# One decoder block: two FFNs, retention, sliding-window and cross attention

A Trainium2 kernel in Tile, and a series of changes to it. Each change is traced through the code, then its result is given.

The kernel is a list of `Unit` objects, each a matrix product whose weights stream through `wpool` in 4 KiB-per-partition steps on the SyncE queue. Weights and activations are split into high and low F32R parts, and `three` accumulates three TensorE products per tile in PSUM. After each step `clock[0]` advances by one, and `later` queues the work between products (norms, rotary embedding, attention, transposes) for a given clock, so the order of tracing is fixed in Python. `cross` transposes 32 by 32 blocks on VectorE and sends the result through a DRAM box and back into `z`. Activation tiles share the 13 `blk` and 7 `t2k` slots of the `work` pool, and the dependencies recorded between traced instructions order the engines.

## The inputs

The reference program's inputs, by name, type and shape:

~~~text
x: float32 [1, 256, 2048]
mem: float32 [1, 256, 2048]
ffn1_norm: float32 [1, 2048]
ffn1_w_gate: float32 [1, 2048, 5632]
ffn1_w_up: float32 [1, 2048, 5632]
ffn1_w_down: float32 [1, 5632, 2048]
mix_norm: float32 [1, 2048]
w_in: float32 [1, 2048, 5376]
ret_gn_gain: float32 [1, 1024]
swa_sinks: float32 [1, 16]
w_out: float32 [1, 2048, 2048]
xa_norm: float32 [1, 2048]
mem_norm: float32 [1, 2048]
xa_wq: float32 [1, 2048, 2048]
xa_wkv: float32 [1, 2048, 4096]
xa_wo: float32 [1, 2048, 2048]
ffn2_norm: float32 [1, 2048]
ffn2_w_gate: float32 [1, 2048, 5632]
ffn2_w_up: float32 [1, 2048, 5632]
ffn2_w_down: float32 [1, 5632, 2048]
final_norm: float32 [2048]
~~~

## The kernel

This version passes the check below.

~~~python
import math
from contextlib import ExitStack
import numpy as np
import concourse.bass as bass
import concourse.tile as tile
from concourse import mybir
from concourse.masks import make_identity
from concourse._compat import with_exitstack
F32 = mybir.dt.float32
F32R = mybir.dt.float32r
AF = mybir.ActivationFunctionType
ALU = mybir.AluOpType
AX = mybir.AxisListType
P = 128
S = 256
D = 2048
DFF = 5632
KD = D // P
RH = 8
SH = 16
EPS = 1e-6
NEG = -3.0e38
C_COSR, C_SINR, C_COSS, C_SINS, C_MASK, C_END = 0, 256, 512, 640, 768, 1024
G_FFN1, G_MIX, G_XA, G_MEM, G_FFN2, G_GN = 0, 16, 32, 48, 64, 80
LOOKAHEAD = 3
AHEAD = 4
TAIL = 4
WARM = 9
FIRST = 16
TURN = 6
SWA_EVERY = 5
@with_exitstack
def decoder_block(ctx: ExitStack, tc: tile.TileContext, a: dict, out: bass.AP):
    nc = tc.nc
    const = ctx.enter_context(tc.tile_pool(name="const", bufs=1))
    wpool = ctx.enter_context(tc.tile_pool(name="wpool", bufs=4))
    work = ctx.enter_context(tc.tile_pool(name="work", bufs=1))
    small = ctx.enter_context(tc.tile_pool(name="small", bufs=8))
    dram = ctx.enter_context(tc.tile_pool(name="dram", bufs=4, space=bass.MemoryType.DRAM))
    ps_acc = ctx.enter_context(tc.tile_pool(name="ps_acc", bufs=2, space=bass.MemoryType.PSUM))
    ps_tmp = ctx.enter_context(tc.tile_pool(name="ps_tmp", bufs=4, space=bass.MemoryType.PSUM))
    uid = [0]
    def nm(s):
        uid[0] += 1
        return f"{s}_{uid[0]}"
    def blk(dt=F32R):
        return work.tile([P, 4, 2, S], dt, tag="blk", name=nm("blk"), bufs=13)
    def t2k(dt=F32):
        return work.tile([P, 512], dt, tag="t2k", name=nm("t2k"), bufs=7)
    def tmp_ps(dt=F32):
        return ps_tmp.tile([P, 512], dt, tag="tmp", name=nm("tmp"))
    def sm(n, tag="sm"):
        return small.tile([P, n], F32, tag=tag, name=nm(tag))
    def copy(dst, src, **kw):
        return nc.scalar.activation(dst, src, AF.Copy, **kw)
    def halves(hi, lo, src):
        copy(hi, src)
        nc.vector.tensor_tensor(lo, src, hi, ALU.subtract)
    hT = [const.tile([P, 4, S], F32, tag=f"h{b}", name=f"h{b}") for b in range(4)]
    gains = const.tile([P, 88], F32, tag="gains", name="gains")
    ident = const.tile([P, P], F32, tag="ident", name="ident")
    ctab = const.tile([P, C_END], F32, tag="ctab", name="ctab")
    sinks = const.tile([P, SH], F32, tag="sinks", name="sinks")
    mhalf = const.tile([P, 4], F32, tag="mhalf", name="mhalf")
    nc.scalar.dma_start(hT[0][:, :1, :], a["x"][:P, :1, :])
    nc.scalar.dma_start(gains, a["gains"])
    make_identity(nc, ident)
    nc.vector.memset(mhalf, -0.5)
    ones = const.tile([P, 1], F32, tag="ones", name="ones")
    nc.vector.memset(ones, 1.0)
    warm = tmp_ps()
    for _ in range(WARM):
        nc.tensor.matmul(warm[:, :P], ident, ident, start=True, stop=True)
    st = {}
    units = []
    tasks = []
    clock = [0]
    def later(delay, fn):
        tasks.append((clock[0] + delay, len(tasks), fn))
    def when(ready, delay, fn):
        def attempt():
            if ready():
                fn()
            else:
                later(1, attempt)
        later(delay, attempt)
    def order(after, ins):
        tc.add_manual_dep(
            ins, after.name,
            mybir.DependencyInfo(mybir.DependencyClass.NoSync, mybir.DependencyReason.DATA),
            reason="program order",
        )
    anchored = (mybir.EngineType.PE, mybir.EngineType.Activation, mybir.EngineType.DVE)
    seen = [0, {}]
    def look():
        known = nc.cur_bb.bb.instructions
        for ins in known[seen[0] :]:
            seen[1][ins.engine] = ins
        seen[0] = len(known)
        return dict(seen[1])
    def run(x):
        tasks.remove(x)
        last = look()
        at = seen[0]
        x[2]()
        for ins in nc.cur_bb.bb.instructions[at:]:
            if ins.engine in anchored and ins.engine in last:
                order(last[ins.engine], ins)
    def run_due():
        while True:
            due = [x for x in tasks if x[0] <= clock[0]]
            if not due:
                return
            run(min(due, key=lambda x: (x[0], x[1])))
    def run_until(ready):
        while not ready():
            run(min(tasks, key=lambda x: (x[0], x[1])))
    class Unit:
        def __init__(self, w, index, n, lhs, done, blocks, per_half=False, pair=False):
            self.w, self.n, self.lhs, self.done = w[2 * index : 2 * index + 2] if pair else w[index], n, lhs, done
            self.blocks, self.per_half, self.pair = list(blocks), per_half, pair
            self.then = None
            units.append(self)
        def steps(self):
            per = 1024 // self.n
            out = [
                (self, b, range(i * per, (i + 1) * per), b if self.pair else b * (4 // per) + i)
                for b in self.blocks
                for i in range(4 // per)
            ]
            return [x + (i == 0, i == len(out) - 1) for i, x in enumerate(out)]
    def together():
        units[-2].then = units[-1]
    def all_steps():
        out = []
        rest = list(units)
        while rest:
            u = rest.pop(0)
            x = u.steps()
            if u.then is None:
                out += x
            else:
                y = rest.pop(0).steps()
                nx, ny = (sum(z[1] == s[-1][1] for z in s) for s in (x, y))
                out += x[:-nx] + y[:-ny] + x[-nx:] + y[-ny:]
        return out
    def load(w, piece, count):
        wf = wpool.tile([P, 2, 1024], F32, tag="wf", name=nm("wf"), bufs=3)
        nc.sync.dma_start(wf[:, :count, :], w[piece : piece + count].rearrange("c p n -> p c n"))
        return [wf[:, i, :] for i in range(count)]
    def load_pair(w, piece):
        wf = wpool.tile([P, 2, 1024], F32, tag="wf", name=nm("wf"), bufs=3)
        nc.sync.dma_start(wf, w[:, piece].rearrange("f p n -> p f n"))
        v = wf.rearrange("p f (k n) -> p k f n", n=S)
        return [v[:, 2 * i : 2 * i + 2] for i in range(2)]
    def split(wf, n, parts, after=None):
        wh, wl = (wpool.tile([P, 1024], F32R, tag=x, name=nm(x)) for x in ("wh", "wl"))
        if len(wf.shape) == 4:
            dst = [x.rearrange("p (k f n) -> p k f n", k=2, f=2) for x in (wh, wl)]
            for i in range(parts):
                ks = slice(i * 2 // parts, (i + 1) * 2 // parts)
                halves(dst[0][:, ks], dst[1][:, ks], wf[:, ks])
                if after is not None:
                    after(i)
        else:
            for i in range(parts):
                cs = slice(i * 1024 // parts, (i + 1) * 1024 // parts)
                halves(wh[:, cs], wl[:, cs], wf[:, cs])
        return [x.rearrange("p (k n) -> p k n", n=n) for x in (wh, wl)]
    def pin(engines=None):
        prev = {}
        for ins in nc.cur_bb.bb.instructions:
            if engines is not None and ins.engine not in engines:
                continue
            if ins.engine in prev:
                order(prev[ins.engine], ins)
            prev[ins.engine] = ins
    def run_stream():
        steps = all_steps()
        steps[:FIRST] = [x for y in zip(steps[: FIRST // 2], steps[FIRST // 2 : FIRST]) for x in y]
        loaded = []
        for i in range(0, FIRST, 4):
            if i == 0:
                both, dst = [], []
                for u, _, _, piece, _, _ in steps[:2]:
                    wf = wpool.tile([P, 2, 1024], F32, tag="wf", name=nm("wf"), bufs=3)
                    v = wf.rearrange("p f (k n) -> p k f n", n=S)
                    dst.append(wf)
                    both.append([v[:, 2 * j : 2 * j + 2] for j in range(2)])
                src = [x[0].w[:, x[3]].rearrange("f p n -> p f n") for x in steps[:2]]
                for j, lo, hi in ((0, 0, S), (0, S, 2 * S), (1, 0, 2 * S), (0, 2 * S, 1024), (1, 2 * S, 1024)):
                    if j == 0 and lo > 0:
                        load_x(0, lo // S, hi // S)
                    nc.sync.dma_start(dst[j][:, :, lo:hi], src[j][:, :, lo:hi])
            else:
                load_x(i // 4, 0, 4)
                both = [load_pair(steps[i + j][0].w, steps[i + j][3]) for j in range(2)]
            loaded.extend(both[j][h] for h in range(2) for j in range(2))
        ready = {}
        nxt = [0]
        def fetch(upto):
            while len(loaded) < min(upto, len(steps)):
                at = len(loaded)
                u, piece = steps[at][0], steps[at][3]
                if u.pair:
                    loaded.extend(load_pair(u.w, piece))
                else:
                    two = at + 1 < len(steps) and steps[at + 1][0] is u and steps[at + 1][3] == piece + 1
                    loaded.extend(load(u.w, piece, 1 + two))
        def prepare(upto):
            fetch(upto)
            while nxt[0] < min(upto, len(steps)):
                at = nxt[0]
                if at == 0:
                    ready[at] = split(loaded[at], steps[at][0].n, 2, lambda k: n1.some(0, [hT[0][:, k : k + 1, :]], k))
                else:
                    ready[at] = split(loaded[at], steps[at][0].n, 2 if at < 4 else 1)
                nxt[0] += 1
        def by_tokens(u, acc, x, wh, wl, ks, t, first, last):
            ts = slice(t * P, (t + 1) * P)
            o = acc[:, t, : u.n]
            for i, k in enumerate(ks):
                three(
                    o, x[:, k, 0, ts], x[:, k, 1, ts], wh[:, i, :], wl[:, i, :],
                    first and i == 0, last and i == len(ks) - 1,
                )
        held = []
        for at, (u, b, ks, _, first, last) in enumerate(steps):
            if at < FIRST:
                prepare(at + 2 if at == 0 else at + 1)
                run_due()
                prepare(at + 2 if at < 8 else at + 1 + LOOKAHEAD)
            else:
                run_due()
                if at == FIRST:
                    pin()
                prepare(at + 1 + LOOKAHEAD)
                fetch(at + 1 + LOOKAHEAD + AHEAD)
            run_until(lambda: b in u.lhs)
            x = u.lhs[b]
            if first:
                u.acc = [ps_acc.tile([P, 2, 512], F32, tag="acc", name=nm("acc"))] * 2
                if u.per_half:
                    u.acc[1] = ps_acc.tile([P, 2, 512], F32, tag="acc", name=nm("acc"))
            wh, wl = ready.pop(at)
            if at == 0:
                for i, k in enumerate(ks):
                    for t in range(2):
                        by_tokens(u, u.acc[t], x, wh[:, i : i + 1, :], wl[:, i : i + 1, :], [k], t, first and i == 0, False)
            else:
                for t in range(2):
                    y = (u, u.acc[t], x, wh, wl, ks, t, first, last)
                    if u.per_half and t == 1 and at >= len(steps) - TAIL:
                        held.append(y)
                    else:
                        by_tokens(*y)
            clock[0] += 1
            if last:
                if u.per_half:
                    u.done(u.acc[0], 0)
                    for y in held:
                        by_tokens(*y)
                    u.done(u.acc[1], 1)
                else:
                    u.done(u.acc[0])
        run_until(lambda: not tasks)
        pin([mybir.EngineType.SP])
    def split_turned(tp):
        x = blk()
        for b in range(2):
            ks = slice(2 * b, 2 * b + 2)
            halves(x[:, ks, 0, :], x[:, ks, 1, :], tp[b].rearrange("p (k s) -> p k s", k=2))
        return x
    def gained(x, v, gcol):
        for k in range(v.shape[1]):
            g = gains[:, gcol + k : gcol + k + 1]
            copy(x[:, k, 0, :], v[:, k, :], scale=g)
            nc.vector.scalar_tensor_tensor(x[:, k, 1, :], v[:, k, :], g, x[:, k, 0, :], ALU.mult, ALU.subtract)
    class Norm:
        def __init__(self, gcol, name, delay, spread=False):
            self.gcol, self.delay, self.spreads = gcol, delay, spread
            self.blocks = {}
            self.rs = const.tile([P, 2], F32, tag=name, name=name)
            self.sums = self.rows = None
            self.left = 4
            self.ready = False
        def block(self, b, src):
            self.some(b, src, 0)
        def some(self, b, src, k):
            if b not in self.blocks:
                self.blocks[b] = blk()
            x = self.blocks[b]
            for v in src:
                gained(x[:, k : k + v.shape[1]], v, self.gcol + 4 * b + k)
                k += v.shape[1]
        def stat(self, src):
            for v in src:
                for k in range(0, v.shape[1], 2):
                    y = t2k()
                    nc.scalar.activation(y.rearrange("p (k s) -> p k s", k=2), v[:, k : k + 2, :], AF.Square)
                    if self.sums is None:
                        self.sums = y
                    else:
                        nc.vector.tensor_tensor(self.sums, self.sums, y, ALU.add)
            self.left -= 1
            if self.left == 0:
                later(self.delay, self.finish)
        def finish(self):
            x = self.sums
            nc.vector.tensor_tensor(x[:, :S], x[:, :S], x[:, S:], ALU.add)
            tp = tmp_ps()
            for t in range(2):
                nc.tensor.matmul(tp[:, t : t + 1], x[:, t * P : (t + 1) * P], ones, start=True, stop=True)
            ms = sm(2, "ms")
            nc.vector.tensor_scalar(ms, tp[:, :2], 1.0 / D, EPS, ALU.mult, ALU.add)
            nc.gpsimd.tensor_tensor(self.rs, ms, mhalf[:, :2], ALU.pow)
            self.ready = True
            if self.spreads:
                later(3, self.spread)
        def spread(self):
            rep = t2k()[:, :S]
            for t in range(2):
                nc.vector.tensor_scalar(rep[:, t * P : (t + 1) * P], ones.broadcast_to([P, P]), self.rs[:, t : t + 1], None, ALU.mult)
            def turned():
                tp = tmp_ps()
                for t in range(2):
                    ts = slice(t * P, (t + 1) * P)
                    nc.tensor.transpose(tp[:, ts], rep[:, ts], ident)
                self.rows = work.tile([P, S], F32, tag="rows", name=nm("rows"), bufs=1)
                copy(self.rows, tp[:, :S])
            later(2, turned)
        def scale(self, t):
            return self.rs[:, t : t + 1]
        def spread_over(self, x):
            run_until(lambda: self.rows is not None)
            r = self.rows.rearrange("p (o s) -> p o s", o=1).broadcast_to([P, 2, S])
            nc.vector.tensor_tensor(x, x, r, ALU.mult)
    def squares_of(x):
        return x if len(x.shape) == 4 else x.rearrange("p (q g j) -> p q g j", q=4, g=4)
    def cross(src, then, delay=TURN):
        z = work.tile([P, 2, 512], F32, tag="t4k", name=nm("t4k"), bufs=2)
        for t, v in enumerate(src):
            nc.vector.transpose(z[:, t, :].rearrange("p (g q j) -> p q g j", g=4, q=4), squares_of(v))
        box = dram.tile([2 * P, 512], F32, tag="box", name=nm("box"))
        def write():
            nc.sync.dma_start(box.rearrange("(t p) n -> p t n", t=2), z)
        def read():
            far = box.rearrange("(i r) (g n) -> g r i n", r=32, g=4)
            for g in range(4):
                nc.gpsimd.dma_start(z[32 * g : 32 * g + 32].rearrange("p t (i n) -> p (t i) n", i=4), far[g])
        later(1, write)
        later(2, read)
        later(delay, lambda: then([z[:, t, :].rearrange("p (i q j) -> p q i j", i=4, q=4) for t in range(2)]))
    def halves_of(out, x):
        for t in range(2):
            hi, lo = (x[:, :, c, t * P : (t + 1) * P].rearrange("p q (a j) -> p q a j", a=4) for c in range(2))
            halves(hi, lo, out[t])
        return x
    def three(o, ah, al, bh, bl, start, stop):
        nc.tensor.matmul(o, ah, bh, start=start, stop=False)
        nc.tensor.matmul(o, ah, bl, start=False, stop=False)
        nc.tensor.matmul(o, al, bh, start=False, stop=stop)
    def to_h(w, lhs, factor, blocks, norm=None, then=None):
        def done(acc, b):
            def add(out):
                for t in range(2):
                    v = hT[b][:, :, t * P : (t + 1) * P].rearrange("p q (a j) -> p q a j", a=4)
                    nc.vector.tensor_tensor(v, v, out[t], ALU.add)
                if norm is not None:
                    norm.block(b, [hT[b]])
                    norm.stat([hT[b]])
                if then is not None:
                    then(b)
            if factor == 1.0:
                cross([acc[:, t, :] for t in range(2)], add)
            else:
                s = [t2k() for _ in range(2)]
                for t in range(2):
                    copy(s[t], acc[:, t, :], scale=factor)
                cross(s, add)
        for b in range(4):
            Unit(w, b, 512, lhs, lambda acc, b=b: done(acc, b), blocks, pair=True)
    def ffn(norm, w_gate, w_up, down):
        gated = {}
        made = {}
        acts = {}
        def gate_done(b):
            def done(acc):
                assert norm.ready
                gated[b] = [t2k() for _ in range(2)]
                for t in range(2):
                    nc.scalar.activation(gated[b][t], acc[:, t, :], AF.Silu, scale=norm.scale(t))
            return done
        def up_done(b):
            def done(acc):
                s = gated.pop(b)
                for t in range(2):
                    nc.vector.scalar_tensor_tensor(s[t], acc[:, t, :], norm.scale(t), s[t], ALU.mult, ALU.mult)
                def made(out):
                    acts[b] = halves_of(out, blk())
                cross(s, made)
            return done
        for g, fbs in enumerate((range(0, 6), range(6, 11))):
            for b in fbs:
                Unit(w_gate, b, 512, norm.blocks, gate_done(b), range(4), pair=True)
                Unit(w_up, b, 512, norm.blocks, up_done(b), range(4), pair=True)
                if b == 0 and norm is not n1:
                    together()
            down(g, acts, fbs)
    n1 = Norm(G_FFN1, "n1", 2)
    for b in range(4):
        if b == 0:
            later(0, lambda: n1.some(0, [hT[0][:, 2:, :]], 2))
        else:
            later(4 * b - 1, lambda b=b: n1.block(b, [hT[b]]))
        later(4 * b + 2 * (b < 3), lambda b=b: n1.stat([hT[b]]))
    def load_x(b, lo, hi):
        nc.sync.dma_start(hT[b][:, lo:hi, :], a["x"][b * P : (b + 1) * P, lo:hi, :])
    def load_tables():
        nc.sync.dma_start(ctab, a["ctab"])
        nc.sync.dma_start(sinks, a["sinks"])
    later(24, load_tables)
    nmix = Norm(G_MIX, "nmix", 3, spread=True)
    def near_mix(b):
        if b == 0:
            st["dmat"] = blk(F32).rearrange("p k c s -> p (k c) s")
            nc.sync.dma_start(st["dmat"], a["dmat"].rearrange("p (n s) -> p n s", n=RH))
    def ffn1_down(g, acts, fbs):
        if g == 0:
            to_h(a["ffn1_w_down"], acts, 0.5, fbs)
        else:
            to_h(a["ffn1_w_down"], acts, 0.5, fbs, nmix, near_mix)
    ffn(n1, a["ffn1_w_gate"], a["ffn1_w_up"], ffn1_down)
    mixT = {}
    def rope(x, t, nh, dst):
        c, s1, s2 = (
            ctab[:, at + t * 64 : at + t * 64 + w].rearrange("p (o d) -> p o d", o=1).broadcast_to([P, nh, w])
            for at, w in ((C_COSS, 64), (C_SINS, 32), (C_SINS + 32, 32))
        )
        r = t2k()[:, : nh * 64].rearrange("p (n d) -> p n d", n=nh)
        nc.vector.tensor_tensor(r[:, :, :32], x[:, :, 32:], s1, ALU.mult)
        nc.vector.tensor_tensor(r[:, :, 32:], x[:, :, :32], s2, ALU.mult)
        nc.vector.tensor_tensor(x, x, c, ALU.mult)
        nc.vector.tensor_tensor(dst, x, r, ALU.add)
    def scaled(acc, t, n, norm):
        x = t2k()
        copy(x[:, :n], acc[:, t, :n], scale=norm.scale(t))
        return x
    def skv_done(acc):
        box = blk().rearrange("p k c s -> p (k c s)")
        st["k"] = box[:, :1024].rearrange("p (g c s) -> p g c s", g=2, c=2)
        st["v"] = box[:, 1024:1536].rearrange("p (t c d) -> p t c d", t=2, c=2)
        kd = []
        for t in range(2):
            x = scaled(acc, t, 256, nmix)
            halves(st["v"][:, t, 0, :], st["v"][:, t, 1, :], x[:, P:S])
            r = t2k()[:, :S].rearrange("p (g c d) -> p g c d", g=2, c=2)
            rope(x[:, :P].rearrange("p (g d) -> p g d", g=2), t, 2, r[:, :, 0, :])
            nc.vector.tensor_copy(r[:, :, 1, :], r[:, :, 0, :])
            kd.append(r)
        def turned():
            tp = tmp_ps()
            for g in range(2):
                for t in range(2):
                    nc.tensor.transpose(
                        tp[:, g * S + t * P : g * S + (t + 1) * P], kd[t][:, g, :, :].rearrange("p c d -> p (c d)"),
                        ident,
                    )
            halves(st["k"][:, :, 0, :], st["k"][:, :, 1, :], tp.rearrange("p (g s) -> p g s", g=2))
        later(4, turned)
    def swa_group(g, t, heads, q):
        nh = len(heads)
        nkey = (t + 1) * P
        per = S // nkey
        s = t2k()
        sv3 = s.rearrange("p (n k) -> p n k", n=nh)
        mask = ctab[:, C_MASK + S - nkey : C_MASK + S].rearrange("p (o k) -> p o k", o=1).broadcast_to([P, per, nkey])
        if t == 1:
            ps = tmp_ps().rearrange("p (n k) -> p n k", n=nh)
            for n in range(nh):
                for c in range(2):
                    nc.tensor.matmul(
                        ps[:, n, :], q[:, heads[n], P:], st["k"][:, g, c, :], start=c == 0, stop=c == 1
                    )
            mask = ctab[:, C_MASK : C_MASK + S].rearrange("p (o k) -> p o k", o=1).broadcast_to([P, nh, S])
            nc.vector.scalar_tensor_tensor(sv3, ps, 64 ** -0.5, mask, ALU.mult, ALU.add)
        for b in range(0 if t == 1 else 2):
            ps = tmp_ps().rearrange("p (n c k) -> p n c k", n=per, c=2)
            for n in range(per):
                nc.tensor.matmul(
                    ps[:, n, :, :], q[:, heads[b * per + n], t * P : (t + 1) * P], st["k"][:, g, :, :nkey],
                    start=True, stop=True,
                )
            sb = sv3[:, b * per : (b + 1) * per, :]
            nc.vector.scalar_tensor_tensor(sb, ps[:, :, 0, :], 64 ** -0.5, mask, ALU.mult, ALU.add)
            nc.vector.scalar_tensor_tensor(sb, ps[:, :, 1, :], 64 ** -0.5, sb, ALU.mult, ALU.add)
        h0 = g * 8 + heads[0]
        sk = sinks[:, h0 : h0 + nh]
        m, nmx, den, es = (sm(4, x)[:, :nh] for x in ("m", "nmx", "den", "es"))
        nc.vector.tensor_reduce(m, sv3, AX.X, ALU.max)
        nc.vector.tensor_tensor(m, m, sk, ALU.max)
        nc.vector.tensor_scalar(nmx, m, -1.0, None, ALU.mult)
        nc.vector.tensor_tensor(es, sk, m, ALU.subtract)
        for n in range(nh):
            nc.scalar.activation(sv3[:, n, :], sv3[:, n, :], AF.Exp, bias=nmx[:, n : n + 1], accum_out=den[:, n : n + 1])
        nc.scalar.activation(es, es, AF.Exp)
        nc.vector.tensor_tensor(den, den, es, ALU.add)
        nc.vector.reciprocal(den, den)
        nc.vector.tensor_tensor(
            sv3, sv3, den.rearrange("p (n o) -> p n o", o=1).broadcast_to([P, nh, nkey]), ALU.mult
        )
        return s
    def swa_pair(g, t, groups, q):
        ss = []
        def group(heads):
            ss.append(swa_group(g, t, heads, q))
            if len(ss) == 2:
                cross(ss, second)
        def second(out):
            x = blk().rearrange("p k c s -> p k (c s)").rearrange("p k (n s) -> p k n s", n=4)
            for j in range(2):
                y = out[j]
                if t == 0:
                    halves(*(x[:, 2 * j + c].rearrange("p n (a j) -> p n a j", a=4) for c in range(2)), y)
                else:
                    for kb in range(2):
                        halves(
                            *(
                                x[:, 2 * kb + c, 2 * j : 2 * j + 2, :].rearrange("p n (a j) -> p n a j", a=4)
                                for c in range(2)
                            ),
                            y[:, kb::2],
                        )
            pairs = [[x[:, 2 * kb, :, :], x[:, 2 * kb + 1, :, :]] for kb in range(2)]
            if t == 0:
                for j in range(2):
                    later(3 + j, lambda j=j: swa_values(g, t, groups[j][-1] // 4, pairs[j : j + 1]))
            else:
                later(3, lambda: swa_values(g, t, groups[0][-1] // 4, pairs))
        for heads in groups:
            st["swa_at"] = max(st.get("swa_at", 0) + SWA_EVERY, clock[0] + 1)
            later(st["swa_at"] - clock[0], lambda heads=heads: group(heads))
    def swa_values(g, t, u, probs):
        o = tmp_ps()
        for odd in range(2):
            od = o[:64, odd * S : (odd + 1) * S]
            for kb in range(t + 1):
                ph, pl = (x[:, odd::2, :] for x in probs[kb])
                vh, vl = (st["v"][:, kb, c, g * 64 : (g + 1) * 64] for c in range(2))
                three(od, vh, vl, ph, pl, kb == 0, kb == t)
        if g not in st["swa"]:
            st["swa"][g] = blk()
        x = st["swa"][g][:, 2 * u : 2 * u + 2, :, t * P : (t + 1) * P]
        for odd in range(2):
            rows = slice(odd * 64, odd * 64 + 64)
            halves(x[rows, :, 0, :], x[rows, :, 1, :], o[:64, odd * S : (odd + 1) * S].rearrange("p (k s) -> p k s", k=2))
        st["swa_left"] -= 1
        if st["swa_left"] == 0:
            mixT[2], mixT[3] = st["swa"][0], st["swa"][1]
    def sq_done(g):
        def done(acc):
            if g == 0:
                st["swa"] = {}
                st["swa_left"] = 8
            q = blk().rearrange("p k c s -> p (k c) s")
            rs = [t2k() for _ in range(2)]
            for t in range(2):
                x = scaled(acc, t, 512, nmix)
                rope(x.rearrange("p (n d) -> p n d", n=8), t, 8, rs[t].rearrange("p (n d) -> p n d", n=8))
            def turned(out):
                for t in range(2):
                    for odd in range(2):
                        hi, lo = (
                            q[64 * c : 64 * c + 64, odd::2, t * P : (t + 1) * P].rearrange("p n (a j) -> p n a j", a=4)
                            for c in range(2)
                        )
                        halves(hi, lo, out[t][64 * odd : 64 * odd + 64])
                swa_pair(g, 0, (range(0, 4), range(4, 8)), q)
                for b in range(2):
                    swa_pair(g, 1, (range(4 * b, 4 * b + 2), range(4 * b + 2, 4 * b + 4)), q)
            cross(rs, turned)
        return done
    def rqk_done(g, which):
        def done(acc):
            def finish(out):
                if "rot" not in st:
                    st["rot"] = ctab[:, C_COSR : C_COSR + 512].rearrange("p (c s) -> p c s", c=2)
                    nmix.spread_over(st["rot"])
                if which == 0:
                    st["qk"] = blk(F32)
                qk = st["qk"]
                for t in range(2):
                    x = out[t]
                    cos, sin = (
                        st["rot"][:, c, t * P : (t + 1) * P].rearrange("p (o a j) -> p o a j", o=1, a=4)
                        .broadcast_to([P, 4, 4, 32]) for c in range(2)
                    )
                    r = squares_of(t2k())
                    nc.vector.tensor_tensor(r[:64], x[64:], sin[64:], ALU.mult)
                    nc.vector.tensor_tensor(r[64:], x[:64], sin[:64], ALU.mult)
                    nc.vector.tensor_tensor(x, x, cos, ALU.mult)
                    dst = qk[:, :, which, t * P : (t + 1) * P].rearrange("p q (a j) -> p q a j", a=4)
                    nc.vector.tensor_tensor(dst, x, r, ALU.add)
                if which == 1:
                    for i in range(4):
                        later(4 + i // 2, lambda i=i: ret_scores(g, i, qk))
            cross([acc[:, t, :] for t in range(2)], finish)
        return done
    def ret_scores(g, i, qk):
        ps = tmp_ps()
        nc.tensor.matmul(ps[:, :S], qk[:, i, 1, :P], qk[:, i, 0, :], start=True, stop=True)
        nc.tensor.matmul(ps[:, S : S + P], qk[:, i, 1, P:], qk[:, i, 0, P:], start=True, stop=True)
        sT = t2k()
        dm = st["dmat"][:, g * 4 + i, :]
        nc.vector.tensor_tensor(sT[:, :S], ps[:, :S], dm, ALU.mult)
        nc.vector.tensor_tensor(sT[:, S : S + P], ps[:, S : S + P], dm[:, :P], ALU.mult)
        st["sT", g, i] = sT
    def rv_done(g):
        def done(acc):
            v = [scaled(acc, t, 512, nmix) for t in range(2)]
            st["ret"] = v
            def half(t):
                o = tmp_ps()
                for i in range(4):
                    sT = st["sT", g, i]
                    cols = slice(i * P, (i + 1) * P)
                    if t == 0:
                        nc.tensor.matmul(o[:, cols], sT[:, :P], v[0][:, cols], start=True, stop=True)
                    else:
                        nc.tensor.matmul(o[:, cols], sT[:, P:S], v[0][:, cols], start=True, stop=False)
                        nc.tensor.matmul(o[:, cols], sT[:, S : S + P], v[1][:, cols], start=False, stop=True)
                mv = sm(8, "mv")
                rs = sm(4, "gnr")
                ve = sm(4, "gnv")
                for i in range(4):
                    bs = sm(6, "bs")
                    nc.vector.bn_stats(bs, o[:, i * P : (i + 1) * P])
                    nc.vector.bn_aggr(mv[:, 2 * i : 2 * i + 2], bs)
                mv3 = mv.rearrange("p (n c) -> p n c", c=2)
                nc.vector.tensor_scalar(ve, mv3[:, :, 1], EPS, None, ALU.add)
                nc.gpsimd.tensor_tensor(rs, ve, mhalf, ALU.pow)
                for i in range(4):
                    cols = slice(i * P, (i + 1) * P)
                    nc.vector.tensor_scalar(
                        v[t][:, cols], o[:, cols], mv[:, 2 * i : 2 * i + 1], rs[:, i : i + 1],
                        ALU.subtract, ALU.mult,
                    )
            later(4, lambda: half(1))
            later(5, lambda: half(0))
        return done
    def rg_done(g):
        def done(acc):
            ret = st["ret"]
            for t in range(2):
                sg = t2k()
                nc.scalar.activation(sg, acc[:, t, :], AF.Silu, scale=nmix.scale(t))
                nc.vector.tensor_tensor(ret[t], ret[t], sg, ALU.mult)
            def turned(out):
                x = blk()
                for t in range(2):
                    for k in range(4):
                        hi, lo = (
                            x[:, k, c, t * P : (t + 1) * P].rearrange("p (a j) -> p a j", a=4) for c in range(2)
                        )
                        g1 = gains[:, G_GN + 4 * g + k : G_GN + 4 * g + k + 1]
                        copy(hi, out[t][:, k], scale=g1)
                        nc.vector.scalar_tensor_tensor(lo, out[t][:, k], g1, hi, ALU.mult, ALU.subtract)
                mixT[g] = x
            cross(ret, turned)
            if g == 1:
                for b in range(4):
                    later(4 + 4 * b, lambda b=b: mem_block(b))
        return done
    Unit(a["w_in_skv"], 0, 256, nmix.blocks, skv_done, range(4))
    for g in range(2):
        Unit(a["w_in_sq"], g, 512, nmix.blocks, sq_done(g), range(4))
        if g == 0:
            together()
    for g in range(2):
        for which in range(2):
            Unit(a["w_in_rqk"], which * 2 + g, 512, nmix.blocks, rqk_done(g, which), range(4), pair=True)
        Unit(a["w_in_rvg"], g, 512, nmix.blocks, rv_done(g), range(4))
        Unit(a["w_in_rvg"], 2 + g, 512, nmix.blocks, rg_done(g), range(4))
    nxa = Norm(G_XA, "nxa", 4)
    nmem = Norm(G_MEM, "nmem", 4)
    keys, vals, xo = {}, {}, {}
    def mem_block(b):
        if b % 2 == 0:
            st["mem"] = blk(F32).rearrange("p k c s -> p (k c) s")
        m = st["mem"][:, 4 * (b % 2) : 4 * (b % 2) + 4, :]
        nc.sync.dma_start(m, a["mem"][b * P : (b + 1) * P])
        def made():
            nmem.block(b, [m])
            nmem.stat([m])
        later(3, made)
    def out_done(b):
        nxa.stat([hT[b]])
    to_h(a["w_out"], mixT, 1.0, (0, 2, 3, 1), None, out_done)
    units[-4].then = units[-3]
    def k_done(i):
        put = put_done(nmem, keys, i)
        def done(acc):
            put(acc)
            if i == 0:
                for b in range(4):
                    later(2 + 3 * b, lambda b=b: nxa.block(b, [hT[b]]))
        return done
    def put_done(norm, dst, i, then=None):
        def done(acc):
            s = [scaled(acc, t, 512, norm) for t in range(2)]
            def made(out):
                dst[i] = halves_of(out, blk())
                if then is not None:
                    later(1, then)
            cross(s, made)
        return done
    def v_done(i):
        def done(acc):
            v = blk().rearrange("p k c s -> p (k c s)").rearrange("p (c t n) -> p c t n", c=2, t=2)
            for t in range(2):
                copy(v[:, 0, t, :], acc[:, t, :], scale=nmem.scale(t))
                nc.vector.scalar_tensor_tensor(
                    v[:, 1, t, :], acc[:, t, :], nmem.scale(t), v[:, 0, t, :], ALU.mult, ALU.subtract
                )
            vals[i] = v
            later(2, lambda: values(i))
        return done
    for i in range(4):
        Unit(a["xa_wk"], i, 512, nmem.blocks, k_done(i), range(4), pair=True)
    xscale = 512 ** -0.5
    queries, probs_of = {}, {}
    def attend(i):
        q, k = queries[i], keys[i]
        ps = tmp_ps()
        for t in range(2):
            ts = slice(t * P, (t + 1) * P)
            for d in range(4):
                three(
                    ps[:, t * S : (t + 1) * S], q[:, d, 0, ts], q[:, d, 1, ts], k[:, d, 0, :], k[:, d, 1, :],
                    d == 0, d == 3,
                )
        m, den = sm(2, "xm"), sm(2, "xden")
        p = t2k()
        nc.vector.tensor_reduce(m, ps.rearrange("p (t k) -> p t k", t=2), AX.X, ALU.max)
        nc.vector.tensor_scalar(m, m, -xscale, None, ALU.mult)
        for t in range(2):
            nc.scalar.activation(
                p[:, t * S : (t + 1) * S], ps[:, t * S : (t + 1) * S], AF.Exp,
                bias=m[:, t : t + 1], scale=xscale, accum_out=den[:, t : t + 1],
            )
        nc.vector.reciprocal(den, den)
        for t in range(2):
            ts = slice(t * S, (t + 1) * S)
            nc.vector.tensor_scalar(p[:, ts], p[:, ts], den[:, t : t + 1], None, ALU.mult)
        def probs(out):
            w = blk().rearrange("p k c s -> p k (c s)")
            for j in range(2):
                probs_of[i - 1 + j] = [w[:, 2 * j + c, :] for c in range(2)]
                for t in range(2):
                    hi, lo = (x.rearrange("p (m t a j) -> p t m a j", m=2, t=2, a=4)[:, t] for x in probs_of[i - 1 + j])
                    halves(hi, lo, out[j][:, 2 * t : 2 * t + 2])
        if i % 2 == 0:
            st["p"] = p
        else:
            cross([st["p"], p], probs)
    def values(i):
        v = vals[i]
        ph, pl = probs_of[i]
        o = [tmp_ps() for _ in range(2)]
        for d in range(4):
            ds = slice(d * P, (d + 1) * P)
            for mt in range(2):
                ms = slice(mt * S, (mt + 1) * S)
                three(
                    o[d // 2][:, (d % 2) * S : (d % 2) * S + S], v[:, 0, mt, ds], v[:, 1, mt, ds],
                    ph[:, ms], pl[:, ms], mt == 0, mt == 1,
                )
        xo[i] = split_turned(o)
    for i in range(4):
        Unit(a["xa_wq"], i, 512, nxa.blocks, put_done(nxa, queries, i, lambda i=i: attend(i)), range(4), pair=True)
    for i in range(4):
        Unit(a["xa_wv"], i, 512, nmem.blocks, v_done(i), range(4))
    n2 = Norm(G_FFN2, "n2", 4)
    to_h(a["xa_wo"], xo, 1.0, range(4), n2, lambda b: begin_ffn2(b))
    units[-3].then, units[-4].then = None, units[-3]
    h = []
    parts = const.tile([P, 2, 5], F32, tag="parts", name="parts")
    frs = const.tile([P, 2], F32, tag="frs", name="frs")
    fgain = {}
    def turn_h(b):
        if b == 0:
            h.extend(blk(F32).rearrange("p k c s -> p (k c s)") for _ in range(2))
        def made(out):
            for t in range(2):
                copy(squares_of(h[t][:, b * 512 : (b + 1) * 512]), out[t])
        cross([hT[b][:, :, t * P : (t + 1) * P].rearrange("p q (a j) -> p q a j", a=4) for t in range(2)], made)
    def squares(part, src):
        junk = t2k()
        nc.scalar.activation(junk[:, : src.shape[-1]], src, AF.Square, accum_out=part)
    def ffn2_down(g, acts, fbs):
        for nb in range(4):
            if g == 0:
                Unit(a["ffn2_w_down"], nb, 512, acts, lambda acc, nb=nb: first_down(nb, acc), fbs)
            elif nb < 3:
                Unit(a["ffn2_w_down"], nb, 512, acts, lambda acc, nb=nb: last_down(nb, acc), fbs)
            else:
                Unit(a["ffn2_w_down"], nb, 512, acts, very_last, fbs, per_half=True)
    def add_down(acc, t, at, width, a0=0):
        hs = h[t][:, at : at + width]
        nc.vector.scalar_tensor_tensor(hs, acc[:, t, a0 : a0 + width], 0.5, hs, ALU.mult, ALU.add)
        return hs
    def first_down(nb, acc):
        for t in range(2):
            add_down(acc, t, nb * 512, 512)
    def last_down(nb, acc):
        for b in (2, 3) if nb == 2 else (nb,):
            fgain[b] = t2k()
            nc.sync.dma_start(fgain[b], a["final_norm"][:, b * 512 : (b + 1) * 512].broadcast_to([P, 512]))
        for t in range(2):
            hs = add_down(acc, t, nb * 512, 512)
            squares(parts[:, t, nb : nb + 1], hs)
            nc.vector.tensor_tensor(hs, hs, fgain[nb], ALU.mult)
    def very_last(acc, t):
        for c in range(2):
            hs = add_down(acc, t, 1536 + c * S, S, c * S)
            squares(parts[:, t, 3 + c : 4 + c], hs)
        rs = frs[:, t : t + 1]
        ms = sm(1, "ms")
        nc.vector.tensor_reduce(ms, parts[:, t, :], AX.X, ALU.add)
        nc.vector.tensor_scalar(ms, ms, 1.0 / D, EPS, ALU.mult, ALU.add)
        nc.gpsimd.tensor_tensor(rs, ms, mhalf[:, :1], ALU.pow)
        for b in (1, 0, 3, 2):
            o = t2k()
            hs = h[t][:, b * 512 : (b + 1) * 512]
            if b == 3:
                nc.vector.scalar_tensor_tensor(o, hs, rs, fgain[3], ALU.mult, ALU.mult)
            elif b == 1:
                nc.vector.tensor_scalar(o, hs, rs, None, ALU.mult)
            else:
                copy(o, hs, scale=rs)
            nc.sync.dma_start(out[t * P : (t + 1) * P, b * 512 : (b + 1) * 512], o)
    def begin_ffn2(b):
        if b == 3:
            for b in range(4):
                later(19 + 16 * b, lambda b=b: turn_h(b))
    ffn(n2, a["ffn2_w_gate"], a["ffn2_w_up"], ffn2_down)
    run_stream()
def _tables():
    f = np.float32
    pos = np.arange(S, dtype=f)
    cols = np.zeros((P, C_END), f)
    for d, cc, cs in ((128, C_COSR, C_SINR), (64, C_COSS, C_SINS)):
        inv = f(10000.0) ** (-np.arange(0, d, 2, dtype=f) / f(d))
        ang = pos[:, None] * inv[None, :]
        cos, sin = np.cos(ang), np.sin(ang)
        cos = np.concatenate([cos, cos], axis=1)
        if d == 128:
            cols[:, cc : cc + S] = cos.T
            cols[:, cs : cs + S] = np.concatenate([sin, -sin], axis=1).T
        else:
            sin = np.concatenate([-sin, sin], axis=1)
            cols[:, cc : cc + P] = np.concatenate([cos[:P], cos[P:]], axis=1)
            cols[:, cs : cs + P] = np.concatenate([sin[:P], sin[P:]], axis=1)
    q = np.arange(P)[:, None]
    k = np.arange(P)[None, :]
    cols[:, C_MASK : C_MASK + P] = np.where(k > q, 0.0, NEG)
    cols[:, C_MASK + P : C_MASK + S] = np.where(k <= q, 0.0, NEG)
    j = np.arange(P)[:, None].astype(np.float64)
    c = np.arange(S)[None, :].astype(np.float64)
    dmat = np.zeros((P, RH * S), f)
    for n in range(RH):
        lg = np.log1p(-np.exp2(-5.0 - n))
        dmat[:, n * S : (n + 1) * S] = np.where(c >= j, np.exp(np.maximum(c - j, 0.0) * lg), 0.0) * 128.0 ** -0.5
    return cols, dmat
def _pieces(w, n):
    k = 1024 // n
    return w.reshape(w.shape[0] // (k * P), k, P, w.shape[1] // n, n).transpose(3, 0, 2, 1, 4).reshape(
        w.shape[1] // n, -1, P, 1024
    )
def _turned(x):
    return x.T.reshape(4, 4, P, S).transpose(0, 2, 1, 3).reshape(4 * P, 4, S)
def kernel(**inputs):
    import concourse.bacc as _bacc
    from concourse.bass_utils import run_bass_kernel_spmd as _run
    x = {k: np.asarray(v) for k, v in inputs.items()}
    arrays = {
        "x": _turned(x["x"][0]),
        "mem": _turned(x["mem"][0]),
        "gains": np.concatenate(
            [x[n].reshape(-1, P) for n in ("ffn1_norm", "mix_norm", "xa_norm", "mem_norm", "ffn2_norm", "ret_gn_gain")]
        ).T,
        "sinks": np.broadcast_to(x["swa_sinks"].reshape(1, SH), (P, SH)),
        "final_norm": x["final_norm"].reshape(1, D),
    }
    arrays["ctab"], arrays["dmat"] = _tables()
    w = {n: x[n][0] for n in x if x[n].ndim == 3}
    for n in ("ffn1_w_gate", "ffn1_w_up", "ffn1_w_down", "w_out", "xa_wq", "xa_wo", "ffn2_w_gate", "ffn2_w_up"):
        arrays[n] = _pieces(w[n], 256)
    arrays["ffn2_w_down"] = _pieces(w["ffn2_w_down"], 512)
    arrays["w_in_rqk"] = _pieces(w["w_in"][:, :2048], 256)
    arrays["w_in_rvg"] = _pieces(w["w_in"][:, 2048:4096], 512)
    arrays["w_in_sq"] = _pieces(w["w_in"][:, 4096:5120], 512)
    arrays["w_in_skv"] = _pieces(w["w_in"][:, 5120:], 256)
    arrays["xa_wk"] = _pieces(w["xa_wkv"][:, :D], 256)
    arrays["xa_wv"] = _pieces(w["xa_wkv"][:, D:], 512)
    arrays = {f"in_{k}": np.ascontiguousarray(v) for k, v in arrays.items()}
    nc = _bacc.Bacc("TRN2", target_bir_lowering=False, num_devices=1)
    aps = {
        k[3:]: nc.dram_tensor(k, v.shape, mybir.dt.from_np(v.dtype), kind="ExternalInput").ap()
        for k, v in arrays.items()
    }
    out = nc.dram_tensor("out", (S, D), F32, kind="ExternalOutput").ap()
    with tile.TileContext(nc) as tc:
        decoder_block(tc, aps, out)
    r = _run(nc, [arrays], core_ids=[0])
    return r.results[0]["out"].reshape(1, S, D)
~~~

## The check

Each version is built for the chip and then run in the instruction-level simulator with its race detector on. The run must end, and the outputs must be finite and agree with the reference within bounds. A version can fail by a data race (a PSUM bank conflict among them), a semaphore race, a deadlock, NaN or inf, wrong values, a read of memory that it has not written, or a refusal by the build. The simulator fills memory that was never written with NaN and refuses most reads of bytes that still belong to an earlier tile. Tile gives a tile its slot at its first write; tiles of one tag take their slots in the order in which the code first writes them, while other ready work may be reordered; a deadlock over slots is found when the kernel is built.

## Change 1, to the kernel above

~~~diff
--- before.py
+++ after.py
@@ -667,9 +667,6 @@
                         nc.vector.scalar_tensor_tensor(lo, out[t][:, k], g1, hi, ALU.mult, ALU.subtract)
                 mixT[g] = x
             cross(ret, turned)
-            if g == 1:
-                for b in range(4):
-                    later(4 + 4 * b, lambda b=b: mem_block(b))
         return done
     Unit(a["w_in_skv"], 0, 256, nmix.blocks, skv_done, range(4))
     for g in range(2):
@@ -695,6 +692,9 @@
         later(3, made)
     def out_done(b):
         nxa.stat([hT[b]])
+        if b == 0:
+            for b in range(4):
+                later(1 + 4 * b, lambda b=b: mem_block(b))
     to_h(a["w_out"], mixT, 1.0, (0, 2, 3, 1), None, out_done)
     units[-4].then = units[-3]
     def k_done(i):
~~~

The change moves the scheduling of the four `mem_block` calls from `rg_done`, for `g == 1`, into `out_done`, once `b == 0` has been added to `hT`. Two things are to be checked: whether `nmem.finish` writes `nmem.rs` before `k_done` first reads it through `scaled`, and whether the `st["mem"]` and `nmem.blocks` tiles still get `blk` slots in their new first-write order.

Call T the clock of the first `w_out` step. Units 0 and 1 interleave as 6, 6, 2 and 2 steps, so unit 0 finishes at T+14. `cross` adds `TURN` = 6, so `add` and then `out_done(0)` run at T+20. `later(1 + 4 * b, ...)` puts `mem_block` at T+21, 25, 29 and 33, and `later(3, made)` puts the fourth `nmem.stat` at T+36. `nmem` has delay 4, so `finish` is due at T+40.

The `w_out` units take 32 steps, and the first `xa_wk` unit runs from T+32 to T+39. Its blocks are made at T+24, 28, 32 and 36 and used from T+32, 34, 36 and 38, so `run_until` pulls nothing forward. After step T+39, `clock[0] += 1` gives T+40 and `u.done(u.acc[0])` runs in that same pass, before the next `run_due()`. `scaled` is traced reading `nmem.rs` ahead of the `ALU.pow` that is its only writer.

The `blk` place holds: four `mixT`, four `nmem.blocks` and two `st["mem"]` tiles make 10 of 13. The scale read from the `nmem` tile is memory never written.

Verdict: it reads memory that it has not written, or goes out of bounds.

Result: the version read memory that it had not written, or went out of bounds.

~~~text
RuntimeError: Attempt to read data for sbuf tensor nmem_106 (id: 19) accessed memory that's uninitialized
~~~

## Change 2, to the kernel above

~~~diff
--- before.py
+++ after.py
@@ -27,7 +27,7 @@
 TAIL = 4
 WARM = 9
 FIRST = 16
-TURN = 6
+TURN = 5
 SWA_EVERY = 5
 @with_exitstack
 def decoder_block(ctx: ExitStack, tc: tile.TileContext, a: dict, out: bass.AP):
@@ -46,7 +46,7 @@
     def blk(dt=F32R):
         return work.tile([P, 4, 2, S], dt, tag="blk", name=nm("blk"), bufs=13)
     def t2k(dt=F32):
-        return work.tile([P, 512], dt, tag="t2k", name=nm("t2k"), bufs=7)
+        return work.tile([P, 512], dt, tag="t2k", name=nm("t2k"), bufs=10)
     def tmp_ps(dt=F32):
         return ps_tmp.tile([P, 512], dt, tag="tmp", name=nm("tmp"))
     def sm(n, tag="sm"):
~~~

The change shortens `TURN`, the default delay before `cross` calls `then`, from 6 to 5, and raises the `t2k` tag from 7 slots to 10. Two things are to be checked: whether every `then` is still traced after the `read` that refills its `z`, and whether the three added `t2k` slots fit in an SBUF partition beside all the other pools.

`cross` queues `write` with delay 1, `read` with delay 2 and `then` with `delay`, which is now 5; every caller takes that default. `run_due` and `run_until` both take the smallest due time first, so the three are traced as write, read, `then`. The instructions of `then` read `z` after the `nc.gpsimd.dma_start` calls that refill it, and the dependency recorded on `z` orders them on the engines. This place holds.

A `blk` tile takes 4 × 2 × 256 × 4 bytes = 8 KiB per partition, and 13 slots take 104 KiB. Ten `t2k` slots of 2 KiB take 20, two `t4k` slots of 4 KiB take 8, and `rows` takes 1, so `work` needs 133 KiB. `wpool` takes 24 KiB for three `wf` and 32 for four each of `wh` and `wl`. `const` takes 16 KiB for `hT`, 4 for `ctab` and about 1 for the rest.

That is 210 KiB before `small`. The Trainium skill's page "SBUF — State Buffer" gives about 208 KiB usable, so the build cannot place the `work` pool.

Verdict: the build refuses it.

Result: the version was refused by the build.

~~~text
ValueError: Not enough space for pool "work" with 133 kb per partition, max_allocated=0 in MemoryType.SB. There was 130.625 kb per partition left
  Pool allocated at kernel.py:37
  line 914, in kernel: decoder_block(tc, aps, out)
~~~

## Change 3, to the kernel above

~~~diff
--- before.py
+++ after.py
@@ -548,19 +548,17 @@
                 ph, pl = (x[:, odd::2, :] for x in probs[kb])
                 vh, vl = (st["v"][:, kb, c, g * 64 : (g + 1) * 64] for c in range(2))
                 three(od, vh, vl, ph, pl, kb == 0, kb == t)
-        if g not in st["swa"]:
-            st["swa"][g] = blk()
         x = st["swa"][g][:, 2 * u : 2 * u + 2, :, t * P : (t + 1) * P]
         for odd in range(2):
             rows = slice(odd * 64, odd * 64 + 64)
             halves(x[rows, :, 0, :], x[rows, :, 1, :], o[:64, odd * S : (odd + 1) * S].rearrange("p (k s) -> p k s", k=2))
         st["swa_left"] -= 1
         if st["swa_left"] == 0:
-            mixT[2], mixT[3] = st["swa"][0], st["swa"][1]
+            mixT[2], mixT[3] = st["swa"]
     def sq_done(g):
         def done(acc):
             if g == 0:
-                st["swa"] = {}
+                st["swa"] = [blk() for _ in range(2)]
                 st["swa_left"] = 8
             q = blk().rearrange("p k c s -> p (k c) s")
             rs = [t2k() for _ in range(2)]
~~~

The change calls `blk()` for both `st["swa"]` tiles in `sq_done` when `g == 0`, instead of at first use in `swa_values`. Two things are to be checked: whether those tiles take their `blk` slots at the same point in the order of first writes as before, and whether `mixT[2]` and `mixT[3]` receive the completed tiles for `g` 0 and 1.

`blk()` only names a tile; by the check's rule its slot comes at its first write. The first write to either `st["swa"]` tile is still the `halves(x[rows, :, 0, :], ...)` line in `swa_values`. For `g` 0 that line is reached through the same `later(3 + j, ...)` task, and for `g` 1 likewise. The two earlier `blk()` calls in `sq_done` issue no instruction and advance only the name counter, so the order of first writes under tag `blk` is the same sequence. No slot is held between `sq_done` and the first `swa_values`.

`st["swa"]` is now a list of two, so `st["swa"][g]` picks entry 0 or 1. Per `g`, `swa_values` runs four times: `u` 0 and 1 for `t` 0, from heads 3 and 7 divided by 4, and `u` 0 and 1 for `t` 1, from heads 1 and 5. These four calls cover columns `2 * u : 2 * u + 2` and both token halves, which is the whole tile. Eight calls bring `st["swa_left"]` from 8 to 0 after the last `halves`, and unpacking gives `mixT[2]` entry 0 and `mixT[3]` entry 1.

Verdict: it passes the check.

Result: the version passed the check.

## Change 4, to the kernel above

~~~diff
--- before.py
+++ after.py
@@ -695,6 +695,9 @@
         later(3, made)
     def out_done(b):
         nxa.stat([hT[b]])
+        if b == 0:
+            for b in range(4):
+                later(1 + 4 * b, lambda b=b: mem_block(b))
     to_h(a["w_out"], mixT, 1.0, (0, 2, 3, 1), None, out_done)
     units[-4].then = units[-3]
     def k_done(i):
~~~

The change makes `out_done` schedule the four `mem_block` calls when `b == 0`, while `rg_done` still schedules them as well. Two things are to be checked: whether `nmem.sums` holds each memory block exactly once when `nmem.finish` reads it, and whether the repeated loads, rewrites of `nmem.blocks` and later uses of `nmem.sums` leave enough `blk` and `t2k` slots to avoid deadlock.

Call T the clock at which `rg_done` for `g == 1` runs, which is also that of the first `w_out` step. Its `mem_block` calls lead to `made` at T+7, 11, 15 and 19. The fourth `nmem.stat` takes `left` from 1 to 0 and queues `finish` for T+23. Unit 0 of `w_out` ends at T+14 and `TURN` adds 6, so `out_done(0)` runs at T+20 and the second `made` calls fall at T+24, 28, 32 and 36. `finish` therefore reads `sums` with each block added once. The four later calls take `left` from 0 down to -4, so `if self.left == 0` is not met again and `rs` keeps its value.

`some` finds `b` in `self.blocks`, so each rewrite puts the same values in the same tile; block 3, the last, is rewritten at T+36 and first read at T+38. `blk` then holds four `mixT`, four `nmem.blocks` and at most two `st["mem"]` tiles, 10 of 13. In `t2k` the long-lived tiles between T+7 and T+42 are `nmem.sums`, until T+36, and `nxa.sums`, until T+42. Each other `y` is released by the add traced right after it, with five slots to share.

Verdict: it passes the check.

Result: the version passed the check.
